# A change to a kernel

A Trainium2 kernel in raw Bass. Each change is traced through the code before it is run; then its result is given, and at the end why.

## The inputs

From the reference program:

~~~python
D_MODEL = 1024
BATCH = 1
SEQ = 128
DEPTH = 2
DEC_BATCH = 1
DEC_SEQ = 256
PAST_LEN = 128
GRID_W = 64
N_MIXERS = 2
EPS = 1e-6
N_MOD = 9
D_FF = 2816
FFN_RES = 0.5
D_RNN = 1280
RG_BLOCKS = 10
RG_BLOCK = D_RNN // RG_BLOCKS
CONV_W = 4
CONV_PAD_L = (CONV_W - 1) // 2
RG_C = 8.0
GLA_HEADS = 4
GLA_QK = D_MODEL // 2
GLA_V = D_MODEL
GLA_DK = GLA_QK // GLA_HEADS
GLA_DV = GLA_V // GLA_HEADS
GLA_RANK = 16
GLA_TAU = 16.0
GLA_CHUNK = 32
GLA_IN = 2 * GLA_QK + 2 * GLA_V + 2 * GLA_RANK
kernel_name = "hybrid_rglru_gla_diffusion_step"
~~~

The reference program's inputs, by name, type and shape:

~~~text
x_prompt: float32 [1, 128, 1024]
x_sample: float32 [1, 256, 1024]
c: float32 [1, 1024]
state_rglru: float32 [1, 1, 2, 1280]
state_gla: float32 [1, 1, 2, 4, 128, 256]
c_ctx: float32 [1024]
ada_w: float32 [2, 1024, 9216]
ada_b: float32 [2, 9216]
norm_g: float32 [2, 3, 1024]
ffn_w_in: float32 [2, 2, 1024, 5632]
ffn_w_out: float32 [2, 2, 2816, 1024]
rg_w_in: float32 [1, 1024, 2560]
rg_conv_w: float32 [1, 4, 1280]
rg_conv_b: float32 [1, 1280]
rg_w_a: float32 [1, 2, 10, 128, 128]
rg_b_a: float32 [1, 2, 1280]
rg_w_i: float32 [1, 2, 10, 128, 128]
rg_b_i: float32 [1, 2, 1280]
rg_lambda: float32 [1, 2, 1280]
rg_w_out: float32 [1, 1280, 1024]
gla_w_in: float32 [1, 1024, 3104]
gla_w_g2: float32 [1, 2, 16, 512]
gla_b_g: float32 [1, 2, 512]
gla_norm: float32 [1, 1024]
gla_w_out: float32 [1, 1024, 1024]
final_norm: float32 [1024]
~~~

## The kernel

This version passes the check below. Parts that the changes do not touch are left out, as marked.

~~~python
from contextlib import ExitStack
import numpy as np
import concourse.bass as bass
from concourse import mybir
F32 = mybir.dt.float32
F32R = mybir.dt.float32r
U8 = mybir.dt.uint8
ACT = mybir.ActivationFunctionType
ALU = mybir.AluOpType
P = 128
D = 1024
DC = D // P
TP, TS = 128, 256
T = TP + TS
GROUPS = [(0, TP, 0), (TP, TS, 1)]
GRID_W = 64
ROWS = TS // GRID_W
EPS = 1e-6
N_MOD = 9
DF = 2816
FC = DF // P
DR = 1280
RC = DR // P
CW = 4
HEADS = 4
DV = 256
RANK = 16
TAU = 16.0
QSCALE = float(P) ** -0.5
NT = T // P
LEVELS = [64, 32, 16, 8, 4, 2, 1]
NLEV = len(LEVELS)
RG_SEQ = [("x", 0), ("x", 1), ("x", 2), ("x", 3), ("x", 4), ("g", 0), ("x", 5), ("b", 0), ("g", 2), ("x", 6),
          ("b", 1), ("g", 3), ("x", 7), ("b", 2), ("g", 4), ("b", 3), ("x", 8), ("b", 4), ("g", 5), ("x", 9),
          ("g", 6), ("b", 5), ("b", 6), ("b", 7), ("g", 7), ("b", 8), ("b", 9), ("g", 8)]
RG_AT = {item: n for n, item in enumerate(RG_SEQ)}
GATE_PAIRS = (0, 8)
GATES_BEFORE = [0, 4, 7, 10, 13, 16, 19, 22, 25, 29]
X_BANK = [0, 1, 2, 3, 0, 1, 0, 1, 0, 1]
X_AFTER_CONV = {4: 1, 5: 2, 6: 5, 7: 6, 8: 7, 9: 8}
B_BANK = [2, 3, 2, 3, 2, 3, 0, 2, 3, 1]
B_AFTER_CONV = {0: 3, 1: 4, 6: 9, 9: 10}
B_AFTER_GELU = {2: 1, 3: 2, 4: 3, 5: 4, 7: 5, 8: 6}
def gates_of(m):
    return (m, m + 1) if m in GATE_PAIRS else (m,)
def block_of(m):
    return RG_AT["g", m] if ("g", m) in RG_AT else RG_AT["g", m - 1]
RING = 4
KH = FC // 2
WMAX = KH * P
PHASES = [("ffn_in0", 2 * FC, DC * P), ("ffn_out0", 2 * DC, WMAX), ("rg", len(RG_SEQ), DC * P),
# ... lines 52 to 56 left out
BASE, WIDTH, COUNT = {}, [], {}
# ... lines 58 to 61 left out
BLOCKS = len(WIDTH)
ADA_PER_LAYER = N_MOD * DC
ADA_START = 2 * DC
ADA_TURNS = (FC - 2) // 4
ADA_TURN = [6, 4, 4]
ADA_LAST = [2, 4, 4]
ADA_IN = [ADA_TURNS * ADA_TURN[f] + ADA_LAST[f] for f in range(3)]
ADA_OUT = 2 * DC
assert ADA_START + sum(ADA_IN) + 3 * ADA_OUT == 2 * ADA_PER_LAYER
ADA_PE = 7
ADA_ORDER = [7, 0, 8, 1, 9, 2, 10, 3, 11, 4, 12, 5, 13, 6, 14, 15]
ADA_RING = 2
SMALL = {}
_at = 0
for _name, _w in [("c", 2 * DC), ("ada_b", 2 * ADA_PER_LAYER), ("norm_g", 6 * DC), ("final_g", DC),
                  ("conv_w", RC * CW), ("conv_b", RC), ("gate_b", 4 * RC), ("lam", 2 * RC), ("h0", 2 * RC),
                  ("gla_b", 2 * HEADS), ("gla_g", DC), ("wz", DC * 2 * RANK), ("ident", P)]:
    SMALL[_name] = (_at, _at + _w)
    _at += _w
SMALL_W = _at
def build(nc, d):
    ctx = ExitStack()
    def sb(name, shape, dt=F32, scope=None):
        return (scope or ctx).enter_context(nc.sbuf_tensor(name, shape, dt))
    def sem(name):
        return ctx.enter_context(nc.semaphore(name))
    with ctx:
# ... lines 89 to 112 left out
        h_hi = sb("h_hi", [P, DC, T], F32R, hbuf_scope)
# ... lines 114 to 147 left out
        y_out = sb("y_out", [P, DC, T], F32, out_scope)
        out_scope.close()
        mask_in = y_out[:, :, :].rearrange("p m t -> p (m t)")[:, 0:NLEV * P]
        sb("span_all", [P, 2 * DC * T + 2 * FC * T], F32, ctx)
        extra = sb("extra", [P, 2 * D], F32, ctx)
# ... lines 153 to 162 left out
        zT = extra[0:2 * RANK, at:at + T]
        masks = sb("masks", [P, NLEV, P], U8, ctx)
        reset = sb("reset", [P, T], F32, ctx)
        WZ = (DC - 1) * 2 * RANK + P
        wz_hi = sb("wz_hi", [P, WZ], F32R, ctx)
        wz_lo = sb("wz_lo", [P, WZ], F32R, ctx)
        bank = [ctx.enter_context(nc.psum_tensor(f"bank{i}", [P, 512], F32)) for i in range(4)]
        wide = ctx.enter_context(nc.psum_tensor("wide", [P, 1024], F32))
        bank += [wide[:, 0:512], wide[:, 512:1024]]
        bank += [ctx.enter_context(nc.psum_tensor(f"bank{i}", [P, 512], F32)) for i in (6, 7)]
# ... lines 173 to 175 left out
        def sm(name):
            a, b = SMALL[name]
            return small[:, a:b]
# ... lines 179 to 187 left out
        gla_g = sm("gla_g")
        wz = small[:, SMALL["wz"][0]:SMALL["wz"][0] + WZ]
        ident = sm("ident")
        s0 = ada_raw[:, :, :].rearrange("p a b -> p (a b)").rearrange("p (h d v) -> p h d v", h=HEADS, d=2)
        small_loaded = sem("small_loaded")
        masks_loaded = sem("masks_loaded")
        masks_made = sem("masks_made")
        wg2_loaded = sem("wg2_loaded")
        x_loaded = [sem(f"x_loaded{m}") for m in range(DC)]
# ... lines 197 to 205 left out
        ada_used = sem("ada_used")
        csil_ready = sem("csil_ready")
        ada_half = sem("ada_half")
        ada_by_dve = sem("ada_by_dve")
# ... lines 210 to 224 left out
        y_ready = sem("y_ready")
# ... lines 226 to 273 left out
        kt_copied = sem("kt_copied")
        u_done = sem("u_done")
        u_copied = sem("u_copied")
        st_ready = sem("st_ready")
        o_done = sem("o_done")
        o_copied = sem("o_copied")
        r_copied = sem("r_copied")
        state_out = sem("state_out")
        osum = sem("osum")
        osum_done = sem("osum_done")
        ostd = sem("ostd")
        osr = sem("osr")
        osg = sem("osg")
        og = sem("og")
        oghi = sem("oghi")
        og_ready = sem("og_ready")
        class Seq:
            def __init__(self, eng, s):
                self.eng, self.s, self.n, self.i, self.per = eng, s, 0, None, 0
            def value(self):
                return self.n if self.i is None else self.i * self.per + self.n
            def mark(self, ins):
                ins.then_inc(self.s, 1)
                self.n += 1
            def wait(self):
                self.eng.wait_ge(self.s, self.value())
            def step(self, ins):
                self.mark(ins)
                self.wait()
        def layer_of(q):
            return q // 3, q % 3
        def col_major(ap, q, n):
            if q == 4 and n == TS:
                return ap.rearrange("p (w r) -> p r w", w=GRID_W)
            return ap
        def row_major(ap, q, n):
            if q == 4 and n == TS:
                return ap.rearrange("p (r w) -> p r w", r=ROWS)
            return ap
        ZZ_AT = [(0, 1, 2, 3), (4, 5), (6, 7), ()]
        zz_tmp = [tmp_a[:, 0, 0:T], tmp_a[:, 1, 0:T], ss[:, :], sq[:, :]]
        V_BANKS = [0, 1, 2, 3, 6, 7]
        TURN_AT, STATE_AT, OUT_AT, SUM_AT = [8, 10, 12, 14], [9, 11, 13, 15], [10, 12, 14], [12, 14]
        score_buf = [tmp_b[:, 0, 0:T], tmp_b[:, 1, 0:T], scores[:, :]]
        osum_ps = bank[1][:, T:T + HEADS * NT]
        diags = [diag[:, :, :]] + [b[:, :].rearrange("p (a b) -> p a b", a=NT) for b in (sq_last, ss, sq)]
        block = ctx.enter_context(nc.Block())
        @block.sync
        def _(sp):
            def load_block(src, i, b):
                s = b % RING
                sp.dma_start(raw[:, s, 0:src.shape[2]],
                             src[bass.ds(RING * i + b, 1)].rearrange("a p k -> p (a k)")).then_inc(w_loaded[s], 16)
            def phase(name, src):
                base = BASE[name]
                start = 0 if base else 1
                with sp.Fori(start, COUNT[name] // RING) as i:
                    for b in range(RING):
                        sp.wait_ge(w_split, RING * i + (base + b - RING + 1))
                        load_block(src, i, b)
            sp.dma_start(small[:, :], d["small"]).then_inc(small_loaded, 16)
            sp.dma_start(extra[:, :], d["c_row"].to_broadcast([P, 2 * D])).then_inc(crow_loaded, 16)
            for s in range(ADA_START // 2):
                sp.dma_start(ada_first[:, 2 * s:2 * s + 2, :],
                             d["ada_w"][2 * s:2 * s + 2].rearrange("a p k -> p a k")
                             ).then_inc(ada_first_loaded[s], 16)
                sp.dma_start(x[:, s, :], d["x"][:, s, :]).then_inc(x_loaded[s], 16)
            for b in range(RING):
                load_block(d["ffn_in"][0], 0, b)
            phase("ffn_in0", d["ffn_in"][0])
            phase("ffn_out0", d["ffn_out"][0])
            for n, (kind, m) in enumerate(RG_SEQ):
                s, g = n % RING, len(gates_of(m))
                sp.wait_ge(w_split, BASE["rg"] + n - RING + 1)
                if kind == "g":
                    sp.dma_start(raw[:, s, 0:g * 4 * P].rearrange("p (a k) -> p a k", a=g),
                                 d["rg_gates"][m:m + g].rearrange("a p k -> p a k")).then_inc(w_loaded[s], 16)
                else:
                    sp.dma_start(raw[:, s, 0:DC * P], d["rg_in"][2 * m + (kind == "b")]).then_inc(w_loaded[s], 16)
            phase("rg_out", d["rg_out"])
            for f in (1, 2):
                phase(f"ffn_in{f}", d["ffn_in"][f])
                phase(f"ffn_out{f}", d["ffn_out"][f])
            for name in ("gla_qk", "gla_v", "gla_r", "gla_out"):
                phase(name, d[name])
                if name == "gla_qk":
                    sp.wait_ge(ada_used, 2 * ADA_PER_LAYER)
                    sp.dma_start(ada_raw[:, :, :].rearrange("p a b -> p (a b)"), d["s0"]).then_inc(s0_loaded, 16)
            phase("ffn_in3", d["ffn_in"][3])
            phase("ffn_out3", d["ffn_out"][3])
            for m in range(DC):
                sp.wait_ge(h_ready, 8 * 6 + m + 1)
                sp.dma_start(d["y"][:, m, :], y_out[:, m, :]).then_inc(out_done, 16)
            sp.wait_ge(out_done, 16 * DC)
            sp.wait_ge(state_out, 16 * (HEADS + 1))
        @block.gpsimd
        def _(pool):
            seq = Seq(pool, pool_seq)
            pool.memset(ones[:, :], 1.0).then_inc(consts, 1)
            pool.memset(eps[:, :], EPS).then_inc(consts, 1)
            pool.memset(reset[:, :], 1.0).then_inc(consts, 1)
            pool.wait_ge(consts, 3)
            pool.memset(reset[:, :].rearrange("p (n t) -> p n t", t=P)[:, :, 0:1], 0.0).then_inc(consts, 1)
            def ada_run(first, n):
                with pool.Fori(0, n // ADA_RING) as i:
                    for b in range(ADA_RING):
                        pool.wait_ge(ada_used, ADA_RING * i + (first + b - ADA_RING + 1))
                        pool.wait_ge(consts, 1)
                        pool.dma_start(ada_raw[:, b, :],
                                       d["ada_w"][bass.ds(ADA_RING * i + (first + b), 1)].rearrange("a p k -> p (a k)")
                                       ).then_inc(ada_loaded[b], 16)
            def ada_load(n):
                pool.wait_ge(ada_used, n - ADA_RING + 1)
                pool.dma_start(ada_raw[:, n % ADA_RING, :], d["ada_w"][n]).then_inc(ada_loaded[n % ADA_RING], 16)
            def low_y(m):
                pool.wait_ge(rg_yhi, m + 1)
                nc.gpsimd.tensor_tensor(y_lo[:, m, :], y32[:, m, :], y_hi[:, m, :].bitcast(F32),
                                        ALU.subtract).then_inc(rg_yready, 1)
            n_ada = ADA_START
            for f in (0, 1, 2):
                ada_run(n_ada, ADA_IN[f])
                n_ada += ADA_IN[f]
                for n in range(n_ada, n_ada + ADA_OUT):
                    ada_load(n)
                n_ada += ADA_OUT
                if f == 0:
                    for m in range(RC):
                        pool.wait_ge(rg_scanned, 2 * m + 2)
                        s = s_slot[m % len(s_slot)]
                        nc.gpsimd.tensor_copy(rg_state[:, 0, m:m + 1], s[:, 0, TP - 1:TP])
                        nc.gpsimd.tensor_copy(rg_state[:, 1, m:m + 1], s[:, 1, 0:1]).then_inc(rg_kept, 1)
                        if m >= 2:
                            low_y(m - 2)
                    for m in (RC - 2, RC - 1):
                        low_y(m)
            def squares(hd):
                pool.wait_ge(o_copied, hd + 1)
                if hd:
                    pool.wait_ge(osum_done, hd)
                nc.gpsimd.tensor_tensor(ss[:, :], qk[:, hd, 0, :], qk[:, hd, 0, :], ALU.mult)
                nc.gpsimd.tensor_tensor(sq[:, :], qk[:, hd, 1, :], qk[:, hd, 1, :], ALU.mult).then_inc(osum, 1)
            for hd in range(HEADS):
# ... lines 416 to 418 left out
                for l, s in enumerate(LEVELS):
                    n = hd * NLEV + l
                    if hd == HEADS - 1 and l == 3:
                        squares(1)
                    if n >= 2:
                        pn = n - 2
                        pool.wait_ge(s_done, pn // NLEV * (NLEV + 1) + pn % NLEV + 2)
                    f, b = (bcum[:, hd, j, :].rearrange("p (n h s) -> p n h s", h=2, s=s) for j in range(2))
                    eq, ek = (ebuf[:, n % 2, j, :].rearrange("p (n h s) -> p n h s", h=2, s=s) for j in range(2))
# ... lines 428 to 437 left out
        def _(pe):
            def tile(out, slot, ks, hi, lo, start, stop, at=0):
                for j, k in enumerate(ks):
                    w = slice((at + j) * P, (at + j + 1) * P)
                    pe.matmul(out, w_hi_sb[:, slot, w], hi[k], start=start and j == 0, stop=False)
                    pe.matmul(out, w_hi_sb[:, slot, w], lo[k], start=False, stop=False)
                    last = pe.matmul(out, w_lo_sb[:, slot, w], hi[k], start=False,
                                     stop=stop and j == len(ks) - 1)
                return last
# ... lines 447 to 449 left out
            def norm_sums(q):
                pe.wait_ge(sq_added, (DC - 2) * (q + 1))
                if q == 0:
                    pe.wait_ge(consts, 1)
                pe.wait_ge(sq_ready, q + 1)
                for t in range(NT):
                    tok = slice(t * P, (t + 1) * P)
                    pe.matmul(sum_ps[:, t:t + 1], ss[:, tok], ones[:, 0:1], start=True, stop=False)
                    last = pe.matmul(sum_ps[:, t:t + 1], sq_last[:, tok], ones[:, 0:1], start=False, stop=True)
                last.then_inc(sum_done, 1)
            def norm(q):
                if q:
                    norm_sums(q)
                pe.wait_ge(diag_ready, q + 1)
                pe.matmul(rinv, ones[:, :], diag[:, :, :].rearrange("p a b -> p (a b)"), start=True,
                          stop=True).then_inc(rinv_ready, 1)
# ... lines 466 to 480 left out
            def one_tile_blocks(name, chunks, ks, hi_ready, ready, n0, early=5):
                base, n = BASE[name], COUNT[name]
                if base:
                    pe.wait_ge(drained, base)
                arriving(base, ks, chunks, hi_ready, ready, n0, early)
                with pe.Fori(1, n // RING) as i:
                    for b in range(RING):
                        pe.wait_ge(drained, RING * i + (base + b - RING + 1))
                        pe.wait_ge(w_split, RING * i + (base + b + 1))
                        tile(bank[b][:, 0:T], b, ks, *chunks, True, True).then_inc(w_used, 1)
            def ffn_out(f):
                base, n = BASE[f"ffn_out{f}"], COUNT[f"ffn_out{f}"]
                with pe.Fori(0, n // RING) as i:
                    for b in range(RING):
                        half, t = b % 2, b // 2
                        if half == 0:
                            pe.wait_ge(drained, RING * i + (base + b - 2))
                        if b == 1:
                            pe.wait_ge(a_ready, FC * (f + 1))
                        pe.wait_ge(w_split, RING * i + (base + b + 1))
                        tile(bank[t][:, 0:T], b, range(KH * half, KH * half + KH), *a_chunks,
                             half == 0, half == 1).then_inc(w_used, 1)
            def ffn(f, q):
                norm(q)
                one_tile_blocks(f"ffn_in{f}", h_chunks, range(DC), hhi_ready, h_ready, DC * q)
                pe.wait_ge(a_ready, FC * f + KH)
                ffn_out(f)
            pe.wait_ge(csil_ready, 1)
            for n, j in enumerate(ADA_ORDER):
                if j < ADA_PE:
# ... lines 511 to 565 left out
            for k in range(DC):
                w = slice(2 * RANK * k, 2 * RANK * k + P)
                pe.matmul(bank[4][:, 0:T], wz_hi[:, w], h_hi[:, k, :], start=k == 0, stop=False)
                pe.matmul(bank[4][:, 0:T], wz_hi[:, w], h_lo[:, k, :], start=False, stop=False)
                last = pe.matmul(bank[4][:, 0:T], wz_lo[:, w], h_hi[:, k, :], start=False, stop=k == DC - 1)
            last.then_inc(z_done, 1)
# ... lines 572 to 601 left out
            def r_block(b):
                n = BASE["gla_r"] + b
                if b < 2:
                    pe.wait_ge(drained, BASE["gla_r"])
                else:
                    pe.wait_ge(r_copied, b - 1)
                pe.wait_ge(w_split, n + 1)
                tile(bank[b % 2][:, 0:T], b % RING, range(DC), *h_chunks, True, True).then_inc(w_used, 1)
            def level(n):
                hd, l = divmod(n, NLEV + 1)
                if n >= 2:
                    pe.wait_ge(s_drained, n - 1)
                else:
                    pe.wait_ge(zz_drained, 2 * HEADS)
                if l:
                    pe.wait_ge(qkt_ready, hd * NLEV + l)
                    e = ebuf[:, (hd * NLEV + l - 1) % 2, :, :]
                else:
                    e = qk[:, hd, :, :]
# ... lines 621 to 624 left out
            def turn_keys(hd):
                pe.wait_ge(kbar_ready, hd + 1)
                if hd:
                    pe.wait_ge(st_ready, hd)
                for j in range(4):
                    last = pe.transpose(bank[2][:, j * P:(j + 1) * P], kbar[:, j, :], ident)
                last.then_inc(kt_done, 1)
            def chunk_states(hd):
                pe.wait_ge(kt_copied, hd + 1)
                if hd:
                    pe.wait_ge(u_copied, hd)
                for j, t in enumerate((0, 0, 1, 2)):
                    last = pe.matmul(bank[3 - j // 2][:, (j % 2) * DV:(j % 2 + 1) * DV], kbar_t[:, j, :],
                                     vt[:, t, hd * DV:(hd + 1) * DV], start=True, stop=True)
                last.then_inc(u_done, 1)
            def outputs(hd):
                pe.wait_ge(st_ready, hd + 1)
                pe.wait_ge(q_ready, hd + 1)
                pe.wait_ge(s_drained, (hd + 1) * (NLEV + 1))
                if hd:
                    pe.wait_ge(o_copied, hd)
# ... lines 646 to 650 left out
                        out = bank[6 + c][:, tok]
                        last = pe.matmul(out, vt[:, t, vc], score_buf[hd % 3][:, tok], start=True, stop=t == 0)
                        if t:
                            stok = slice((t - 1) * P, t * P)
                            sf = s0[:, hd, 0, cs] if t == 1 else mst[:, 0, cs]
                            sbk = s0[:, hd, 1, cs] if t == 2 else mst[:, 1, cs]
                            pe.matmul(out, sf, qfb[:, 0, stok], start=False, stop=False)
                            last = pe.matmul(out, sbk, qfb[:, 1, stok], start=False, stop=True)
                last.then_inc(o_done, 1)
            def output_sums(hd, r_blocks):
                pe.wait_ge(osum, hd + 1)
                pe.wait_ge(r_copied, r_blocks // 2 * 2)
                for t in range(NT):
                    tok = slice(t * P, (t + 1) * P)
                    out = osum_ps[:, hd * NT + t:hd * NT + t + 1]
                    pe.matmul(out, ss[:, tok], ones[:, 0:1], start=True, stop=False)
                    last = pe.matmul(out, sq[:, tok], ones[:, 0:1], start=False, stop=True)
                last.then_inc(osum_done, 1)
            for s in range(2 * DC):
                if s < DC:
                    value_block(s)
                else:
                    r_block(s - DC)
                level(2 * s)
                level(2 * s + 1)
                if s == DC + 1:
                    pe.wait_ge(s0_loaded, 16)
                if s in OUT_AT:
                    outputs(OUT_AT.index(s))
                if s in SUM_AT:
                    output_sums(SUM_AT.index(s), s - DC + 1)
                if s in TURN_AT:
                    turn_keys(TURN_AT.index(s))
                if s in STATE_AT:
                    chunk_states(STATE_AT.index(s))
            outputs(HEADS - 1)
            for hd in range(len(SUM_AT), HEADS):
                output_sums(hd, DC)
            for hd in range(HEADS):
                pe.wait_ge(odiag, hd + 1)
                if hd == 0:
                    pe.wait_ge(o_copied, HEADS)
                    pe.wait_ge(u_copied, HEADS)
                pe.matmul(bank[4 + hd][:, 0:T], ones[:, :], diags[hd].rearrange("p a b -> p (a b)"), start=True,
                          stop=True).then_inc(obc, 1)
            one_tile_blocks("gla_out", h_chunks, range(DC), oghi, og_ready, 0)
            ffn(3, 5)
            norm(6)
        @block.scalar
        def _(act):
            A = nc.scalar.activation
            seq = Seq(act, act_seq)
            def hi_of(n, i=None, per=0):
                s = n % RING
                off = 0 if i is None else i
                act.wait_ge(w_loaded[s], off * 16 + 16 * (n // RING + 1))
                if i is not None or n >= RING:
                    act.wait_ge(w_used, off * RING + (n - RING + 1))
                w = WIDTH[n]
                A(w_hi_sb[:, s, 0:w], raw[:, s, 0:w], ACT.Copy).then_inc(w_hi, 1)
            def ahead(n):
                if n + RING < BLOCKS:
                    hi_of(n + RING)
            def norm_stats(q):
                if q == 0:
                    for m in range(DC - 1):
                        square(0, m)
                    act.wait_ge(x_loaded[DC - 1], 16)
                    act.wait_ge(consts, 2)
                else:
                    act.wait_ge(x_ready, DC * q)
                A(sq_last[:, :], x[:, DC - 1, :], ACT.Square).then_inc(sq_ready, 1)
                nc.scalar.preload_act_table_set("sqrt_and_others")
                if q == 0:
                    for n in range(RING - 1):
                        hi_of(n)
                act.wait_ge(sum_done, q + 1)
                A(rstd[:, 0:NT], sum_ps, ACT.Sqrt, bias=eps[:, :], scale=1.0 / D).then_inc(std_ready, 1)
            def norm_apply(q, tables):
                nc.scalar.preload_act_table_set(tables)
                layer, j = layer_of(q)
                for m in range(DC):
                    act.wait_ge(y_ready, DC * q + m + 1)
                    for t0, n, g in GROUPS:
                        shift = mod[:, layer, 3 * j * DC + m, g:g + 1]
                        last = A(col_major(h_hi[:, m, t0:t0 + n], q, n), row_major(tmp_a[:, m % 2, t0:t0 + n], q, n),
                                 ACT.Identity, bias=shift)
                    last.then_inc(hhi_ready, 1)
            def norm(q, tables):
                norm_stats(q)
                norm_apply(q, tables)
            def ffn_in(f):
                base = BASE[f"ffn_in{f}"]
                def turn(i):
                    off = 0 if i is None else i
                    for p in range(2):
                        pp = FC - 2 + p if i is None else p
                        act.wait_ge(w_used, off * RING + (base + 2 * pp + 1))
                        A(tmp_b[:, p, 0:T], bank[2 * p][:, 0:T], ACT.Silu).then_inc(silu_ready, 1)
                        for b in range(2):
                            if i is None:
                                ahead(base + 2 * pp + b)
                            else:
                                hi_of(base + 2 * p + b + RING, i)
                        act.wait_ge(drained, off * RING + (base + 2 * pp + 2))
                        act.wait_ge(consts, 1)
                        out = a_hi[:, pp, :] if i is None else \
                            a_hi[:, bass.ds(i * 2 + p, 1), :].rearrange("p a t -> p (a t)")
                        A(out, tmp_a[:, p, 0:T], ACT.Copy).then_inc(ahi_ready, 1)
                with act.Fori(0, FC // 2 - 1) as i:
                    turn(i)
                turn(None)
            def square(q, m):
                if q:
                    act.wait_ge(x_ready, DC * (q - 1) + m + 1)
                else:
                    act.wait_ge(x_loaded[m], 16)
                if m == 0:
                    if q:
                        act.wait_ge(sum_done, q)
                    A(ss[:, :], x[:, m, :], ACT.Square).then_inc(sq_made, 1)
                    return
                act.wait_ge(sq_added, (DC - 2) * q + m - 1)
                A(sq[:, :], x[:, m, :], ACT.Square).then_inc(sq_made, 1)
            def only_weights(name, q=None, per=1):
                for b in range(COUNT[name]):
                    ahead(BASE[name] + b)
                    if q and b % per == per - 1 and b // per < DC - 1:
                        square(q, b // per)
            def copy_states(hd):
                act.wait_ge(u_done, hd + 1)
                if hd:
                    act.wait_ge(state_out, 16 * (hd + 1))
                A(pst[:, :, :], bank[3][:, :].rearrange("p (a b) -> p a b", a=2), ACT.Copy).then_inc(u_copied, 1)
                act.wait_ge(u_copied, hd + 1)
                act.dma_start(d["gla_state"][hd], pst[:, :, :]).then_inc(state_out, 16)
            def copy_outputs(hd):
                act.wait_ge(o_done, hd + 1)
                for c in range(2):
                    last = A(qk[:, hd, c, :], bank[6 + c][:, 0:T], ACT.Copy)
                last.then_inc(o_copied, 1)
            act.wait_ge(small_loaded, 16)
            A(csil[:, :, :], csm, ACT.Silu).then_inc(csil_ready, 1)
            act.wait_ge(crow_loaded, 16)
            A(crow, crow, ACT.Silu).then_inc(crow_ready, 1)
            norm_stats(0)
            hi_of(RING - 1)
            A(wz_hi[:, :], wz, ACT.Copy).then_inc(csil_ready, 1)
            act.dma_start(mask_in, d["masks"]).then_inc(masks_loaded, 16)
            act.wait_ge(masks_loaded, 16)
            A(masks[:, :, :], mask_in.rearrange("p (a b) -> p a b", a=NLEV), ACT.Copy).then_inc(masks_made, 1)
            act.wait_ge(masks_made, 1)
            norm_apply(0, "silu_and_others")
            ffn_in(0)
            A(rgc[:, 5, :], lam, ACT.Abs).then_inc(act_seq, 1)
            seq.n += 1
            seq.wait()
            A(rgc[:, 6, :], rgc[:, 5, :], ACT.Exp, scale=-1.0).then_inc(rgc_ready, 1)
            act.wait_ge(rgc_ready, 2)
            A(rgc[:, 8, :], rgc[:, 7, :], ACT.Ln).then_inc(rgc_ready, 1)
            only_weights("ffn_out0", 1, 2)
            norm(1, "exp_and_others")
            base = BASE["rg"]
            act.wait_ge(rgc_ready, 4)
            def centre_tap(m):
                act.wait_ge(w_used, base + RG_AT["x", m] + 1)
                if m >= 4:
                    act.wait_ge(rg_p, m - 3)
                A(xc[:, m % 4, :], bank[X_BANK[m]][:, 0:T], ACT.Identity, bias=conv_b[:, m:m + 1],
                  scale=conv_w[:, m, 1:2]).then_inc(tap_ready, 1)
            def high_xc(m):
                act.wait_ge(conv_done, m + 1)
                if m == 3:
                    act.wait_ge(gate_done, GATES_BEFORE[1])
                elif m > 3:
                    act.wait_ge(w_used, base + block_of(m - 3) + 1)
                A(xc_hi[:, m % 3, :], xc[:, m % 4, :], ACT.Copy).then_inc(xchi_ready, 1)
            def gates(m):
                n = block_of(m)
                a, s = a_slot[m % 4], s_slot[m % 4]
                col = [slice(dr * RC + m, dr * RC + m + 1) for dr in range(2)]
                for dr in range(2):
                    act.wait_ge(gate_done, GATES_BEFORE[m] + dr + 1)
                    A(bank[6 + dr][:, 0:T], bank[6 + dr][:, 0:T], ACT.Tanh, bias=rgc[:, 0, col[dr]],
                      scale=0.5).then_inc(tanh_a, 1)
                for dr in range(2):
                    if dr == 1 and m == gates_of(RG_SEQ[n][1])[-1]:
                        act.wait_ge(w_used, base + n + 1)
                    else:
                        act.wait_ge(gate_done, GATES_BEFORE[m] + 3 + dr)
                    A(bank[4 + dr][:, 0:T], bank[4 + dr][:, 0:T], ACT.Tanh, bias=rgc[:, 1, col[dr]],
                      scale=0.5).then_inc(tanh_i, 1)
                    act.wait_ge(tanh_a, 2 * m + dr + 1)
                    if m >= 4:
                        act.wait_ge(rg_yc, m - 3)
                        act.wait_ge(rg_kept, m - 3)
                    A(a[:, dr, :], bank[6 + dr][:, 0:T], ACT.Exp, bias=rgc[:, 2, col[dr]],
                      scale=rgc[:, 2, col[dr]]).then_inc(gate_read, 1)
                    A(s[:, dr, :], bank[6 + dr][:, 0:T], ACT.Tanh, bias=rgc[:, 4, col[dr]],
                      scale=rgc[:, 4, col[dr]]).then_inc(gate_read, 1)
            def root(m):
                act.wait_ge(gate_read, 4 * m + 4)
                A(s_slot[m % 4], s_slot[m % 4], ACT.Sqrt, scale=0.25).then_inc(rg_root, 1)
            def gelu(m):
                act.wait_ge(w_used, base + RG_AT["b", m] + 1)
                A(gate[:, m, :], bank[B_BANK[m]][:, 0:T], ACT.Gelu_apprx_tanh).then_inc(gelu_ready, 1)
            def high_y(m):
                act.wait_ge(rg_yc, m + 1)
                A(y_hi[:, m, :], y32[:, m, :], ACT.Copy).then_inc(rg_yhi, 1)
            centre_tap(0)
            ahead(base + 0)
            centre_tap(1)
            high_xc(0)
            centre_tap(2)
            ahead(base + 1)
            ahead(base + 2)
            ahead(base + 3)
            centre_tap(3)
            high_xc(1)
            ahead(base + 4)
            gates(0)
# ... lines 872 to 964 left out
            only_weights("rg_out", 2, 1)
            norm(2, "silu_and_others")
            ffn_in(1)
            only_weights("ffn_out1", 3, 2)
            norm(3, "silu_and_others")
            ffn_in(2)
            only_weights("ffn_out2", 4, 2)
# ... lines 972 to 976 left out
            act.wait_ge(z_done, 1)
            A(zT, bank[4][0:2 * RANK, 0:T], ACT.Copy).then_inc(z_copied, 1)
            for b in range(RING, DC):
                n = BASE["gla_qk"] + b
                act.wait_ge(w_used, n + 1)
                act.wait_ge(drained, n)
                A(qk[:, b // 2, b % 2, :], bank[b % RING][:, 0:T], ACT.Copy,
                  scale=1.0 if b % 2 else QSCALE).then_inc(drained, 1)
                ahead(n)
# ... lines 986 to 999 left out
            for s in range(2 * DC):
                for n in (2 * s, 2 * s + 1):
                    hd, l = divmod(n, NLEV + 1)
                    if l:
                        n = hd * NLEV + l - 1
                        act.wait_ge(d_ready, n + 1)
                        e = ebuf[:, n % 2, :, :]
                        A(e, e, ACT.Exp, scale=1.0 / TAU).then_inc(e_ready, 1)
                if s - 1 in TURN_AT:
                    hd = TURN_AT.index(s - 1)
                    act.wait_ge(kt_done, hd + 1)
                    A(kbar_t[:, :, :], bank[2][:, :].rearrange("p (a b) -> p a b", a=4), ACT.Copy
                      ).then_inc(kt_copied, 1)
                    if hd:
# ... lines 1014 to 1033 left out
                if s == DC - 1:
                    act.wait_ge(w_used, BASE["gla_r"])
                    for j in range(3):
                        last = A(vt[:, j // 2, 512 * (j % 2):512 * (j % 2) + 512], bank[V_BANKS[j]][:, :], ACT.Copy)
                    last.then_inc(v_copied, 1)
                if s >= DC:
                    act.wait_ge(w_used, BASE["gla_v"] + s + 1)
                    A(sr[:, s - DC, :], bank[s % 2][:, 0:T], ACT.Copy).then_inc(r_copied, 1)
            copy_states(HEADS - 1)
            act.wait_ge(r_copied, DC)
# ... lines 1044 to 1048 left out
            for m in range(DC):
                act.wait_ge(og, m + 1)
                A(h_hi[:, m, :], sr[:, m, :], ACT.Copy).then_inc(oghi, 1)
            only_weights("gla_out", 5, 1)
            norm(5, "silu_and_others")
            ffn_in(3)
            only_weights("ffn_out3", 6, 2)
            norm_stats(6)
        @block.vector
        def _(dve):
            V = nc.vector
            seq = Seq(dve, dve_seq)
            def lo_of(n, i=None):
                s = n % RING
                off = 0 if i is None else i
                w = WIDTH[n]
                dve.wait_ge(w_hi, off * 2 * RING + (n + 1))
                V.tensor_tensor(w_lo_sb[:, s, 0:w], raw[:, s, 0:w], w_hi_sb[:, s, 0:w].bitcast(F32),
                                ALU.subtract).then_inc(w_split, 1)
            def ahead(n):
                if n + RING < BLOCKS:
                    lo_of(n + RING)
            def take_mods(j0, j1, n, src=None):
                dve.wait_ge(ada_used, n)
                bias = ada_b[:, j0:j1].rearrange("p (j a) -> p j a", a=1).to_broadcast([P, j1 - j0, 2])
                out = mod_all[:, j0:j1, :]
                seq.step(V.tensor_tensor(out, out if src is None else src, bias, ALU.add))
            def ada_block(w, out, n, done, before):
                if before is not None:
                    dve.wait_ge(done, before)
                V.tensor_tensor_reduce(wide[:, :], w, crow[:, 0, :], 1.0, 0.0, ALU.mult, ALU.add,
                                       accum_out=out[:, 0:1]).then_inc(ada_half, 1)
                dve.wait_ge(ada_half, n + 1)
                V.tensor_tensor_reduce(wide[:, :], w, crow[:, 1, :], 1.0, 0.0, ALU.mult, ALU.add,
                                       accum_out=out[:, 1:2]).then_inc(done, 1)
            def ada_at(first, b, i=None, per=0):
                n = first + b
                s = n % ADA_RING
                off = 0 if i is None else per * i
                dve.wait_ge(ada_loaded[s], (0 if i is None else i * (16 * per // ADA_RING))
                            + 16 * ((n - ADA_START) // ADA_RING + 1))
                ada_block(ada_raw[:, s, :], mod_all[:, n, :] if i is None else mod_turn[:, b, :],
                          off + (n - ADA_PE), ada_used, off + n)
            def make_gain(q):
                layer, j = layer_of(q)
                g = norm_g[:, q, :].rearrange("p (k a) -> p k a", a=1).to_broadcast([P, DC, 2])
                seq.step(V.scalar_tensor_tensor(gain[:, q, :, :], mod[:, layer, (3 * j + 1) * DC:(3 * j + 2) * DC, :],
                                                1.0, g, ALU.add, ALU.mult))
            def make_halfgate(f):
                layer, j = f // 2, 2 * (f % 2)
                seq.step(V.tensor_scalar(halfgate[:, f, :, :], mod[:, layer, (3 * j + 2) * DC:(3 * j + 3) * DC, :],
                                         0.5, None, ALU.mult))
            def norm_stats(q):
                dve.wait_ge(std_ready, q + 1)
                seq.step(V.reciprocal(rstd[:, 0:NT], rstd[:, 0:NT]))
                V.tensor_tensor(diag[:, :, :], ident.rearrange("p (a b) -> p a b", a=1).to_broadcast([P, NT, P]),
                                rstd[:, 0:NT].rearrange("p (a b) -> p a b", b=1).to_broadcast([P, NT, P]),
                                ALU.mult).then_inc(diag_ready, 1)
            def norm(q, first=None, n=0):
                norm_stats(q)
                if first is not None:
                    take_mods(first, first + n, first + n)
                if q == 2:
                    make_gain(2)
                if q == 3:
                    make_halfgate(2)
                if q == 4:
                    make_gain(5)
                    make_halfgate(3)
                norm_apply(q)
            def norm_apply(q):
                dve.wait_ge(rinv_ready, q + 1)
                if q == 6:
                    for m in range(DC):
                        V.scalar_tensor_tensor(y_out[:, m, :], x[:, m, :], final_g[:, m:m + 1], rinv,
                                               ALU.mult, ALU.mult).then_inc(h_ready, 1)
                    return
                layer, j = layer_of(q)
                def scaled(m):
                    for t0, n, g in GROUPS:
                        last = V.scalar_tensor_tensor(tmp_a[:, m % 2, t0:t0 + n], x[:, m, t0:t0 + n],
                                                      gain[:, q, m, g:g + 1], rinv[:, t0:t0 + n], ALU.mult, ALU.mult)
                    last.then_inc(y_ready, 1)
                def low(m):
                    dve.wait_ge(hhi_ready, DC * q + m + 1)
                    for t0, n, g in GROUPS:
                        shift = mod[:, layer, 3 * j * DC + m, g:g + 1]
                        last = V.scalar_tensor_tensor(col_major(h_lo[:, m, t0:t0 + n], q, n),
                                                      row_major(tmp_a[:, m % 2, t0:t0 + n], q, n), shift,
                                                      col_major(h_hi[:, m, t0:t0 + n].bitcast(F32), q, n),
                                                      ALU.add, ALU.subtract)
                    last.then_inc(h_ready, 1)
                scaled(0)
                for m in range(DC):
                    if m + 1 < DC:
                        if m:
                            dve.wait_ge(h_ready, DC * q + m)
                        scaled(m + 1)
                    low(m)
            def ffn_in(f, ada=None):
                base = BASE[f"ffn_in{f}"]
                per = ADA_TURN[f] if ada is not None else 0
                split = [per // 4 + (p % 2 == 0 and per % 4 > 0) for p in range(4)]
                def ada_part(i, b):
                    if b == 0:
                        dve.wait_ge(turn_taken, i + ((ADA_TURNS + 1) * f + 1))
                    ada_at(ada, b, i, per)
                    if b == per - 1:
                        dve.wait_ge(ada_used, per * i + (ada + per))
                        V.tensor_copy(mod_all[:, bass.ds(per * i + ada, per), :],
                                      mod_turn[:, 0:per, :]).then_inc(turn_taken, 1)
                def pair(i, p):
                    off = 0 if i is None else i
                    pp = FC - 2 + p if i is None else p
                    two = p % 2
                    def weights(b):
                        if i is None:
                            ahead(base + 2 * pp + b)
                        else:
                            lo_of(base + 2 * p + b + RING, i)
                    weights(0)
                    dve.wait_ge(silu_ready, off * 4 + (FC * f + pp + 1))
                    dve.wait_ge(w_used, off * 2 * RING + (base + 2 * pp + 2))
                    dve.wait_ge(w_split, off * 2 * RING + min(base + 2 * pp + RING + 1, BLOCKS))
                    V.tensor_tensor(tmp_a[:, two, :], tmp_b[:, two, :], bank[2 * two + 1][:, 0:T],
                                    ALU.mult).then_inc(drained, 2)
                    weights(1)
                    if ada is not None:
                        if i is None:
                            ada_at(ada + ADA_TURNS * per, p)
                        else:
                            ada_part(i, sum(split[0:p]))
                    dve.wait_ge(ahi_ready, off * 4 + (FC * f + pp + 1))
                    at = slice(pp, pp + 1) if i is None else bass.ds(i * 4 + p, 1)
                    lo, hi = (b[:, at, :].rearrange("p a t -> p (a t)") for b in (a_lo, a_hi))
                    V.tensor_tensor(lo, tmp_a[:, two, :], hi.bitcast(F32), ALU.subtract).then_inc(a_ready, 1)
                    if ada is not None and i is not None:
                        for b in range(sum(split[0:p]) + 1, sum(split[0:p + 1])):
                            ada_part(i, b)
                if ada is not None:
                    V.sem_inc(turn_taken, 1)
                with dve.Fori(0, ADA_TURNS) as i:
                    for p in range(4):
                        pair(i, p)
                for p in range(2):
                    pair(None, p)
                if ada is not None:
                    for b in range(2, ADA_LAST[f]):
                        ada_at(ada + ADA_TURNS * per, b)
            def add_square(q, m):
                dve.wait_ge(sq_made, (DC - 1) * q + m + 1)
                if m > 1:
                    dve.wait_ge(sq_added, (DC - 2) * q + m - 1)
                V.tensor_tensor(ss[:, :], ss[:, :], sq[:, :], ALU.add).then_inc(sq_added, 1)
            def update_x(m, q, bk, scale_of):
                for t0, n, g in GROUPS:
                    last = V.scalar_tensor_tensor(row_major(x[:, m, t0:t0 + n], q, n),
                                                  col_major(bank[bk][:, t0:t0 + n], q, n), scale_of(m, g),
                                                  row_major(x[:, m, t0:t0 + n], q, n), ALU.mult, ALU.add)
                last.then_inc(x_ready, 1)
# ... lines 1209 to 1226 left out
            def mixer_out(name, layer, q, norm_q, first_bank=0):
                base = BASE[name]
                for b in range(DC):
                    dve.wait_ge(w_used, base + b + 1)
                    update_x(b, q, (first_bank + b) % (RING + first_bank), lambda m, g: mod[:, layer, 5 * DC + m, g:g + 1])
                    n_x[0] += 1
                    dve.wait_ge(x_ready, n_x[0])
                    V.sem_inc(drained, 1)
                    ahead(base + b)
                    if 0 < b < DC - 1:
                        add_square(norm_q, b)
            def rg_constants():
                dve.wait_ge(rgc_ready, 1)
                V.tensor_scalar(rgc[:, 7, :], rgc[:, 6, :], 1.0, None, ALU.add).then_inc(rgc_ready, 1)
                dve.wait_ge(csil_ready, 2)
                seq.step(V.tensor_tensor(wz_lo[:, :], wz, wz_hi[:, :].bitcast(F32), ALU.subtract))
                dve.wait_ge(rgc_ready, 3)
                seq.step(V.tensor_scalar(rgc[:, 9, :], rgc[:, 7, :], -1.0, None, ALU.add))
# ... lines 1245 to 1271 left out
            for b in range(1, RING):
                lo_of(b)
            norm_apply(0)
            n_ada = ADA_START
            ffn_in(0, n_ada)
# ... lines 1277 to 1302 left out
            def low_xc(m):
                dve.wait_ge(xchi_ready, m + 1)
                V.tensor_tensor(xc_lo[:, m % 3, :], xc[:, m % 4, :], xc_hi[:, m % 3, :].bitcast(F32),
                                ALU.subtract).then_inc(xc_ready, 1)
            def gated(m):
                dve.wait_ge(tanh_i, 2 * m + 2)
                if m >= 3:
                    dve.wait_ge(rg_scanned, 2 * m - 4)
                ti = wide[:, :].rearrange("p (a b) -> p a b", a=2)[:, :, 0:T]
                xs = xc[:, m % 4:m % 4 + 1, :].to_broadcast([P, 2, T])
                V.scalar_tensor_tensor(u_slot[m % 3], ti, 1.0, xs, ALU.add, ALU.mult).then_inc(rg_p, 1)
            def coefficient(m):
                s = s_slot[m % 4]
                dve.wait_ge(rg_root, m + 1)
                V.scalar_tensor_tensor(s, a_slot[m % 4], 1.0, s, ALU.add, ALU.mult).then_inc(rg_q, 1)
            def driven(m):
                u = u_slot[m % 3]
                dve.wait_ge(rg_q, m + 1)
                dve.wait_ge(rg_p, m + 1)
                V.tensor_tensor(u, u, s_slot[m % 4], ALU.mult).then_inc(rg_u, 1)
            def from_state(m):
                u, a = u_slot[m % 3], a_slot[m % 4]
                dve.wait_ge(rg_u, m + 1)
                V.scalar_tensor_tensor(u[:, 0, TP:TP + 1], a[:, 0, TP:TP + 1], h0[:, 0, m:m + 1],
                                       u[:, 0, TP:TP + 1], ALU.mult, ALU.add).then_inc(rg_first, 1)
            def cut(m):
                a = a_slot[m % 4].rearrange("p d t -> p (d t)")
                dve.wait_ge(rg_first, m + 1)
                V.memset(a[:, TP:TP + T:T - 1], 0.0).then_inc(rg_cut, 1)
            def scans(m):
                u, a, s = u_slot[m % 3], a_slot[m % 4], s_slot[m % 4]
                dve.wait_ge(rg_cut, m + 1)
                for dr in range(2):
                    t = slice(None, None, -1) if dr else slice(None)
                    V.tensor_tensor_scan(s[:, dr, t], a[:, dr, t], u[:, dr, t], h0[:, 1, m:m + 1] if dr else 0.0,
                                         ALU.mult, ALU.add).then_inc(rg_scanned, 1)
            def both_ways(m):
                s = s_slot[m % 4]
                dve.wait_ge(rg_scanned, 2 * m + 2)
                V.tensor_tensor(a_slot[m % 4][:, 0, :], s[:, 0, :], s[:, 1, :], ALU.add).then_inc(rg_sum, 1)
            def outputs(m):
                dve.wait_ge(rg_sum, m + 1)
                dve.wait_ge(gelu_ready, m + 1)
                V.tensor_tensor(y32[:, m, :], a_slot[m % 4][:, 0, :], gate[:, m, :], ALU.mult).then_inc(rg_yc, 1)
# ... lines 1347 to 1488 left out
            def take_qk(b):
                dve.wait_ge(w_used, BASE["gla_qk"] + b + 1)
                V.tensor_scalar(qk[:, b // 2, b % 2, :], bank[b % RING][:, 0:T], 1.0 if b % 2 else QSCALE, None,
                                ALU.mult).then_inc(drained, 1)
# ... lines 1493 to 1518 left out
            last.then_inc(bl_ready, 1)
            dve.wait_ge(masks_made, 1)
            def merge(n):
                hd, l = divmod(n, NLEV + 1)
                buf = score_buf[hd % 3]
                dve.wait_ge(s_done, n + 1)
# ... lines 1525 to 1529 left out
                else:
                    dve.wait_ge(s_drained, n)
                    mask = masks[:, l - 1:l, :].to_broadcast([P, NT, P])
                    V.copy_predicated(buf.rearrange("p (a b) -> p a b", a=NT), mask,
                                      ps.rearrange("p (a b) -> p a b", a=NT)).then_inc(s_drained, 1)
            def states_before(hd):
                dve.wait_ge(u_done, hd + 1)
                dve.wait_ge(s0_loaded, 16)
                for j in range(2):
                    last = V.scalar_tensor_tensor(mst[:, j, :], s0[:, hd, j, :], ebl[:, hd, j:j + 1],
                                                  bank[2][:, j * DV:(j + 1) * DV], ALU.mult, ALU.add)
                last.then_inc(st_ready, 1)
            for s in range(2 * DC):
                if s - 1 in STATE_AT:
                    states_before(STATE_AT.index(s - 1))
                for n in (2 * s, 2 * s + 1):
                    hd, l = divmod(n, NLEV + 1)
                    if l:
                        k = hd * NLEV + l - 1
                        dve.wait_ge(e_ready, k + 1)
                        e = ebuf[:, k % 2, :, :]
# ... lines 1551 to 1573 left out
            states_before(HEADS - 1)
            merge(4 * (NLEV + 1) - 1)
            dve.wait_ge(osr, 1)
            for m in range(DC):
# ... lines 1578 to 1606 left out
def lay_out(i):
    c_ = np.ascontiguousarray
    def cols(v):
        v = np.asarray(v)
        v = v.reshape(v.shape[:-1] + (v.shape[-1] // P, P))
        return c_(np.moveaxis(v, -1, 0))
    def m_tiles(w, m_first=None):
        k, n = w.shape
        return c_(w.reshape(k // P, P, n // P, P).transpose(2, 1, 0, 3).reshape(n // P, P, k))
# ... lines 1616 to 1646 left out
    t = np.arange(P)
    o["masks"] = c_(np.stack([(t[:, None] ^ t[None, :]) // s == 1 for s in LEVELS], axis=1).astype(np.float32)).reshape(P, NLEV * P)
    wz = w[:, 3072:3072 + 2 * RANK].reshape(DC, P, 2 * RANK).transpose(1, 0, 2)
    parts = {"c": np.stack([cols(i["c_ctx"]), cols(i["c"][0])], axis=-1), "ada_b": cols(i["ada_b"]),
             "norm_g": cols(i["norm_g"]), "final_g": cols(i["final_norm"]),
             "conv_w": np.swapaxes(cols(i["rg_conv_w"][0]), 1, 2), "conv_b": cols(i["rg_conv_b"][0]),
             "gate_b": np.stack([cols(i["rg_b_a"][0]), cols(i["rg_b_i"][0])], axis=1), "lam": cols(i["rg_lambda"][0]),
             "h0": cols(i["state_rglru"][0, 0]), "gla_b": cols(i["gla_b_g"][0]), "gla_g": cols(i["gla_norm"][0]),
             "wz": wz, "ident": np.eye(P, dtype=np.float32)}
    o["small"] = c_(np.concatenate([parts[k].reshape(P, -1) for k in SMALL], axis=1))
    return o
def kernel(**inputs):
# ... lines 1659 to 1662 left out
    d = {k: nc.dram_tensor(f"in_{k}", v.shape, mybir.dt.from_np(v.dtype), kind="ExternalInput").ap()
         for k, v in arrays.items()}
    outs = {"y": (P, DC, T), "rg_state": (P, 2, RC), "gla_state": (HEADS, P, 2, DV)}
    for k, s in outs.items():
        d[k] = nc.dram_tensor(f"out_{k}", s, F32, kind="ExternalOutput").ap()
# ... lines 1668 to 1675 left out
~~~

## The check

Each version is built for the chip and then run in the instruction-level simulator with its race detector on. The run must end, and the outputs must be finite and agree with the reference within bounds. A version can fail by a data race, a semaphore race, a deadlock, NaN or inf, wrong values, a read of memory that it has not written, or a refusal by the build. The simulator fills memory that was never written with NaN and refuses most reads of bytes that still belong to an earlier tile.

## Change 1, to the kernel above

~~~diff
--- before.py
+++ after.py
@@ -338,6 +338,8 @@
                              d["ada_w"][2 * s:2 * s + 2].rearrange("a p k -> p a k")
                              ).then_inc(ada_first_loaded[s], 16)
                 sp.dma_start(x[:, s, :], d["x"][:, s, :]).then_inc(x_loaded[s], 16)
+                if s == 3:
+                    sp.dma_start(mask_in, d["masks"]).then_inc(masks_loaded, 16)
             for b in range(RING):
                 load_block(d["ffn_in"][0], 0, b)
             phase("ffn_in0", d["ffn_in"][0])
@@ -715,6 +717,10 @@
                 if q == 0:
                     for m in range(DC - 1):
                         square(0, m)
+                        if m == 4:
+                            act.wait_ge(masks_loaded, 16)
+                            A(masks[:, :, :], mask_in.rearrange("p (a b) -> p a b", a=NLEV),
+                              ACT.Copy).then_inc(masks_made, 1)
                     act.wait_ge(x_loaded[DC - 1], 16)
                     act.wait_ge(consts, 2)
                 else:
@@ -795,12 +801,9 @@
             A(crow, crow, ACT.Silu).then_inc(crow_ready, 1)
             norm_stats(0)
             hi_of(RING - 1)
-            A(wz_hi[:, :], wz, ACT.Copy).then_inc(csil_ready, 1)
-            act.dma_start(mask_in, d["masks"]).then_inc(masks_loaded, 16)
-            act.wait_ge(masks_loaded, 16)
-            A(masks[:, :, :], mask_in.rearrange("p (a b) -> p a b", a=NLEV), ACT.Copy).then_inc(masks_made, 1)
             act.wait_ge(masks_made, 1)
             norm_apply(0, "silu_and_others")
+            A(wz_hi[:, :], wz, ACT.Copy).then_inc(csil_ready, 1)
             ffn_in(0)
             A(rgc[:, 5, :], lam, ACT.Abs).then_inc(act_seq, 1)
             seq.n += 1
~~~

### Trace

1. Hunk 1 (SP): after the s = 3 pair of loads, a DMA of `d["masks"]` into `mask_in`, +16 on `masks_loaded`.
 Hunk 2 (ACT, `norm_stats(0)`): after `square(0, 4)`, a wait for `masks_loaded` 16 and the Copy into `masks`, +1 on `masks_made`.
 Hunk 3 (ACT): the old DMA, its wait and its Copy are removed. `wz_hi`, with its +1 on `csil_ready`, moves behind `norm_apply(0)`. `act.wait_ge(masks_made, 1)` stays.

2. Counts. `masks_loaded` gets 16 from one DMA and is awaited at 16. `masks_made` still gets one increment. It has two printed waits, ACT before `norm_apply(0)` and DVE before `merge`. `csil_ready` still receives two increments, both from ACT. PE's printed wait needs 1, met by `csil`; the wait for 2 can only be met once `wz_hi` completes. No semaphore gains an ambiguous increment.

3. Does SP reach the new DMA? Nothing before it on SP waits: small, crow, then for s = 0..3 an `ada_first` pair and one x tile each. The remaining pairs s = 4..7 follow. The full 16 means that all its data landed, as the Trainium skill's DMA page states.

4. Can ACT stall at the new wait? Its first trips are m = 0 (x_loaded[0], no `sq_added` wait) and m = 1 (`sq_added` 0). At m = 4 it waits `sq_added` 3, supplied by `add_square(0, 1..3)`. Next comes `masks_loaded` 16, depending on SP alone. At m = 5 it waits `sq_added` 4, which `add_square(0, 4)` supplies from `sq_made` 5, already posted before the Copy. At m = 6 it waits 5. No printed DVE step on that chain needs `masks_made`, so no cycle appears.

5. Operands. `mask_in` has 7 * 128 = 896 fp32 columns, and `masks` is [128, 7, 128] U8. The instruction is unchanged and both memories are SBUF. Copy is one of the cheap functions in every table set, so running before the sqrt preload is harmless. The source values are 0 and 1.

6. What else owns the `mask_in` bytes? It is the head of `y_out`, closed before `span_all`, whose 2*8*384 + 2*22*384 = 23040 columns per partition match h_hi, h_lo, a_hi and a_lo. `mask_in` therefore shares bytes with some early buffer. If that is `h_hi`, the first printed writer is `norm_apply(0)`, behind `masks_made` 1. `h_lo` is written after `hhi_ready`, hence after that wait as well. If it is `a_hi` or `a_lo`, those writes come in `ffn_in(0)`, later still.

7. Could it be `ada_first`? That buffer holds 16 * 1024 = 16384 columns, 64 KiB, and probably also lives in the span. Formerly the mask DMA followed ACT's wait for `sum_done` 1. PE issues matmuls in order, so that wait could have covered PE reads of a low ada block. Now the mask DMA follows the ada loads with no wait, and two such writes from one queue are not ordered. An overlap would be a race with the ada load and its reader. Its allocation lies in the omitted lines. The a region is 16896 columns and would hold `ada_first` clear of h, while the retained `masks_made` wait fits `mask_in` lying on `h_hi`. The printed lines show no overlap, though they do not exclude one.

8. Other early writes include `x`, `small`, `extra`, `raw`, `ss`, `sq` and `sq_last`. `extra` and `masks` are allocated after `span_all`, so they are clear of it. The others are live alongside h throughout, so an alias with a head of h is implausible.

9. Is `wz_hi` late for a reader? Printed readers are DVE's `wz_lo` subtraction, behind `csil_ready` 2, and PE's z matmuls in the GLA phase. `rg_constants` first waits `rgc_ready` 1, which ACT posts after `ffn_in(0)`, so `wz_hi` is issued earlier. PE's z matmuls follow work that depends on later ACT output. `wz_hi` has its own allocation, and its source `small` is never rewritten in print.

10. The late DVE read of `masks` is behind `masks_made`; the wait in ACT covers the `h_hi` overwrite of `mask_in`. Counts, order and liveness close. The riskiest access is the unguarded early DMA into `mask_in`: its later reuse closes with `act.wait_ge(masks_made, 1)`, while an alias with `ada_first` stays unseen. The forecast is a pass, with a data race as the alternative.

Verdict before the run: it passes the check (chance of passing: 66 in 100).

### Result

The version passed the check. It also gave the right result on a Trainium2 chip.

## Why change 1 passed

A near version failed with a data race:

~~~text
RaceCondition: Single-core race (core 0)
WRITE(h_hi) without proper synchronization with prior op WRITE(y_out) that updates masks_loaded to 16, but this WRITE only waited on masks_loaded >= 0. The prior op is SDMA packets on HWDGE queue of SP (qSPDynamicHW) engines 0,1,2,3,4,5,6,7,8,9,10,11,12,13,14,15 (#22 on engine 0).
Prior Instruction I-74 :  SP DMACopy out=[dt.float32@y_out_set:[[3072, 128], [1, 896]]] in=[dt.float32@in_masks_set:[[896, 128], [1, 896]]] queue=qSPDynamicHW mode=Copy oob_is_err=True cce_op=AluOpType.bypass single_packet=False ant_dge_precooked=True  update:S[masks_loaded]+=16
[cut]
~~~

From that version to this one:

~~~diff
--- before.py
+++ after.py
@@ -339,7 +339,8 @@
                              ).then_inc(ada_first_loaded[s], 16)
                 sp.dma_start(x[:, s, :], d["x"][:, s, :]).then_inc(x_loaded[s], 16)
+                if s == 3:
+                    sp.dma_start(mask_in, d["masks"]).then_inc(masks_loaded, 16)
             for b in range(RING):
                 load_block(d["ffn_in"][0], 0, b)
-            sp.dma_start(mask_in, d["masks"]).then_inc(masks_loaded, 16)
             phase("ffn_in0", d["ffn_in"][0])
             phase("ffn_out0", d["ffn_out"][0])
@@ -717,4 +718,8 @@
                     for m in range(DC - 1):
                         square(0, m)
+                        if m == 4:
+                            act.wait_ge(masks_loaded, 16)
+                            A(masks[:, :, :], mask_in.rearrange("p (a b) -> p a b", a=NLEV),
+                              ACT.Copy).then_inc(masks_made, 1)
                     act.wait_ge(x_loaded[DC - 1], 16)
                     act.wait_ge(consts, 2)
@@ -797,9 +802,7 @@
             norm_stats(0)
             hi_of(RING - 1)
+            act.wait_ge(masks_made, 1)
             norm_apply(0, "silu_and_others")
             A(wz_hi[:, :], wz, ACT.Copy).then_inc(csil_ready, 1)
-            act.wait_ge(masks_loaded, 16)
-            A(masks[:, :, :], mask_in.rearrange("p (a b) -> p a b", a=NLEV), ACT.Copy).then_inc(masks_made, 1)
-            act.wait_ge(masks_made, 1)
             ffn_in(0)
             A(rgc[:, 5, :], lam, ACT.Abs).then_inc(act_seq, 1)
~~~

`y_out` and `h_hi` share bytes: the near version's message pairs `WRITE(h_hi)` with the earlier `WRITE(y_out)` from the mask DMA. The mask view is 896 columns, so it covers tiles 0 and 1 of `y_out` and 128 columns of tile 2, at 384 columns a tile. The same holds for `h_hi` if both start at the same byte, which the printed lines do not show.

In the near version ACT ran `norm_apply(0, ...)` before `act.wait_ge(masks_loaded, 16)`, so the `h_hi` write had "only waited on masks_loaded >= 0". Nothing ordered it after the DMA.

Here ACT waits for 16 after `square(0, 4)`, copies into `masks`, and passes `act.wait_ge(masks_made, 1)` before `norm_apply(0, ...)`. The first wait orders the DMA write before the `h_hi` write, the second orders the Copy's read of `mask_in` before it.

The rule that decides comes from the message: a compute write that reuses aliased bytes must be ordered after the earlier DMA, as a wait on its semaphore orders it here. The Trainium skill's DMA page adds that only the full 16 means all data landed. Moving the DMA before the ada loads for s = 4..7 raised no report, so no unordered overlap with `ada_first` was found. The `wz_hi` move is safe for its DVE reader, which waits for `csil_ready` 2. The waits that order its PE readers, the z matmuls, are not all printed, and the run reported no race there.

The trace in hindsight. The forecast was right. Step 6 decided it: an alias with `h_hi` is closed by the `masks_made` wait before `norm_apply(0)`; the message confirms that alias, which the trace could only suppose. Step 7 has one false statement: "the mask DMA follows the ada loads". It follows four of the eight ada loads, s = 0..3, blocks 0 to 7; the loads for s = 4..7, blocks 8 to 15, are issued after it, as step 3 had. The counts in steps 2 and 4 and the total of 23040 columns in step 6 recount correctly. Steps 6, 7 and 8 rested on the left-out allocations. The pass settles for the checker the doubt about `ada_first`; the near message places `mask_in` on `h_hi`.

To carry over. When a staging DMA into aliased bytes moves earlier, check that the next write of those bytes is ordered both after the DMA's full count and after the last read of the staged data.
